# A change to a kernel

A Trainium2 kernel in Tile. Each change is traced through the code before it is run; then its result is given, and at the end why.

## The inputs

From the reference program:

~~~python
D_MODEL = 1024
BATCH = 1
SEQ = 1024
DEPTH = 4
N_MIXERS = 4
EPS = 1e-6
CONV_WIDTH = 1024
CONV_K = 3
FOX_HEADS = 8
FOX_HEAD_DIM = 128
FOX_WIDTH = FOX_HEADS * FOX_HEAD_DIM
Q_BLOCK = 128
GDN_HEADS = 8
GDN_HEAD_DIM = 128
GDN_WIDTH = GDN_HEADS * GDN_HEAD_DIM
GDN_CONV_K = 4
GDN_CHUNK = 64
SWA_HEADS = 16
SWA_KV_HEADS = 4
SWA_GROUP = SWA_HEADS // SWA_KV_HEADS
SWA_HEAD_DIM = 64
SWA_WIDTH = SWA_HEADS * SWA_HEAD_DIM
SWA_KV_WIDTH = SWA_KV_HEADS * SWA_HEAD_DIM
WINDOW = 128
ROPE_THETA = 10000.0
N_CONV_LAYERS = (DEPTH + 3) // 4
N_FOX_LAYERS = (DEPTH + 2) // 4
N_GDN_LAYERS = (DEPTH + 1) // 4
N_SWA_LAYERS = DEPTH // 4
kernel_name = "hybrid_interleaved_mixers"
_drawn_inputs = setup_inputs
def setup_inputs(seed: int = 0) -> dict:
    key = jax.random.key(seed)
    ks = jax.random.split(key, 24)
    f32 = jnp.float32
    D = D_MODEL
    def lin(k, shape):
        return jax.random.normal(k, shape, f32) * (shape[-2] ** -0.5)
    x = jax.random.normal(ks[0], (BATCH, SEQ, D), f32)
    offset = jax.random.randint(ks[1], (BATCH, 1), 0, 1024, dtype=jnp.int32)
    positions = offset + jnp.arange(SEQ, dtype=jnp.int32)[None, :]
    norm_w = 1.0 + 0.1 * jax.random.normal(ks[2], (DEPTH, D), f32)
    final_norm_w = 1.0 + 0.1 * jax.random.normal(ks[3], (D,), f32)
    conv_w_in = lin(ks[4], (N_CONV_LAYERS, D, 4 * CONV_WIDTH))
    conv_w_conv = jax.random.normal(ks[5], (N_CONV_LAYERS, CONV_K, CONV_WIDTH), f32) * (CONV_K ** -0.5)
    conv_w_out = lin(ks[6], (N_CONV_LAYERS, CONV_WIDTH, D))
    fox_w_in = lin(ks[7], (N_FOX_LAYERS, D, 4 * FOX_WIDTH + FOX_HEADS))
    fox_b_f = jax.random.uniform(ks[8], (N_FOX_LAYERS, FOX_HEADS), f32, 1.0, 5.0)
    fox_w_out = lin(ks[9], (N_FOX_LAYERS, FOX_WIDTH, D))
    gdn_w_in = lin(ks[10], (N_GDN_LAYERS, D, 4 * GDN_WIDTH + 2 * GDN_HEADS))
    gdn_w_conv = jax.random.normal(ks[11], (N_GDN_LAYERS, GDN_CONV_K, 3 * GDN_WIDTH), f32) * (GDN_CONV_K ** -0.5)
    gdn_a_log = jnp.log(jax.random.uniform(ks[12], (N_GDN_LAYERS, GDN_HEADS), f32, 1.0, 16.0))
    dt = jnp.exp(jax.random.uniform(ks[13], (N_GDN_LAYERS, GDN_HEADS), f32, math.log(1e-3), math.log(1e-1)))
    gdn_dt_bias = dt + jnp.log(-jnp.expm1(-dt))
    gdn_norm_w = 1.0 + 0.1 * jax.random.normal(ks[14], (N_GDN_LAYERS, GDN_HEAD_DIM), f32)
    gdn_w_out = lin(ks[15], (N_GDN_LAYERS, GDN_WIDTH, D))
    swa_w_in = lin(ks[16], (N_SWA_LAYERS, D, 2 * SWA_WIDTH + 2 * SWA_KV_WIDTH))
    swa_sinks = 0.5 * jax.random.normal(ks[17], (N_SWA_LAYERS, SWA_HEADS), f32)
    swa_w_out = lin(ks[18], (N_SWA_LAYERS, SWA_WIDTH, D))
    return {"x": x, "positions": positions, "norm_w": norm_w, "final_norm_w": final_norm_w,
            "conv_w_in": conv_w_in, "conv_w_conv": conv_w_conv, "conv_w_out": conv_w_out,
            "fox_w_in": fox_w_in, "fox_b_f": fox_b_f, "fox_w_out": fox_w_out,
            "gdn_w_in": gdn_w_in, "gdn_w_conv": gdn_w_conv, "gdn_a_log": gdn_a_log, "gdn_dt_bias": gdn_dt_bias,
            "gdn_norm_w": gdn_norm_w, "gdn_w_out": gdn_w_out,
            "swa_w_in": swa_w_in, "swa_sinks": swa_sinks, "swa_w_out": swa_w_out}
def setup_inputs(seed=0):
    import zlib
    import numpy as np
    out = dict(_drawn_inputs(seed))
    spreads = {}
    factors = {'swa_sinks': 22.402}
    for name, (base, spread) in spreads.items():
        noise = np.random.default_rng([zlib.crc32(name.encode()), seed]).standard_normal(out[name].shape)
        drawn = base * np.exp(spread * noise) if base else spread * noise
        out[name] = __import__('jax').numpy.asarray(drawn.astype(out[name].dtype))
    for name, factor in factors.items():
        out[name] = (out[name] * factor).astype(out[name].dtype)
    return out
~~~

## The kernel

This version passes the check below. Parts that the changes do not touch are left out, as marked.

~~~python
import itertools
import math
from contextlib import ExitStack
import numpy as np
import concourse.bass as bass
import concourse.tile as tile
from concourse import bass_utils, mybir
from concourse.masks import make_identity
from concourse._compat import with_exitstack
F32 = mybir.dt.float32
F32R = mybir.dt.float32r
I32 = mybir.dt.int32
# ... lines 13 to 17 left out
P = 128
D = 1024
S = 1024
NC_ = D // P
NH = 2
HT = S // NH
EPS = 1e-6
WB = 6
NB = 3
def finish(steps):
    while True:
        try:
            next(steps)
        except StopIteration as e:
            return e.value
class Core:
    def __init__(self, ctx, tc, a):
# ... lines 35 to 37 left out
        self.const = ec(tc.tile_pool(name="const", bufs=1))
        self.act = ec(tc.tile_pool(name="act", bufs=1))
        self.wp = ec(tc.tile_pool(name="wp", bufs=1))
        self.wk = ec(tc.tile_pool(name="wk", bufs=1))
        self.small = ec(tc.tile_pool(name="small", bufs=2))
        self.ps = ec(tc.tile_pool(name="ps", bufs=1, space=PSUM))
# ... lines 44 to 48 left out
        self.ident = self.const.tile([P, P], F32, name="ident")
# ... lines 50 to 54 left out
        nc.gpsimd.affine_select(out=self.cmask, in_=self.cmask, pattern=[[-1, P]], compare_op=ALU.is_ge,
                                fill=1e30, base=0, channel_multiplier=1)
        self.mhalf = self.const.tile([P, 8], F32, name="mhalf")
# ... lines 58 to 60 left out
    def params(self):
        nc, a = self.nc, self.a
        rows = [("norm_w", 4 * NC_), ("conv_w_conv", 3 * NC_), ("gdn_norm_w", 1), ("final_norm_w", NC_)]
        nr = sum(r for _, r in rows)
        prow = self.tmp("hf", 2)[:nr, :P]
        self.pcol, at = {}, 0
        for nm, r in rows:
            src = a[nm].flatten().rearrange("(r p) -> r p", p=P)
# ... lines 69 to 78 stand in the diff
    def psum(self, tag, bufs=None):
        n = {"pj": 3, "tr": 2}.get(tag, 1) if bufs is None else bufs
        return self.ps.tile([P, 512], F32, name="ps_" + tag, tag=tag, bufs=n)
    def load_w(self, src, cols=P, eng=None):
        return [self.load_wk(src[j * 512:(j + 1) * 512, :], cols, eng) for j in range(2)]
    def load_wk(self, src, cols, eng=None):
        nc = self.nc
        raw = self.wp.tile([P, 4, P], F32, name="wraw", bufs=3)
        nc.sync.dma_start(out=raw[:, :, :cols], in_=src.rearrange("(c p) n -> p c n", p=P))
        return self.split_w(raw, cols, eng)
    def split_w(self, raw, cols, eng=None):
        nc = self.nc
        hi = self.wp.tile([P, 4, P], F32R, name="whi", bufs=WB)
        lo = self.wp.tile([P, 4, P], F32R, name="wlo", bufs=WB)
# ... lines 93 to 95 left out
    def proj(self, w, half, m=P):
        return finish(self.proj_steps(w, half, m))
    def proj_steps(self, w, half, m=P, ps=None, cs=range(NC_)):
        nc = self.nc
        ps = self.psum("pj") if ps is None else ps
        for c in cs:
            hi, lo = w[c // 4]
            hi, lo = hi[:, c % 4, :m], lo[:, c % 4, :m]
            xhi, xlo = self.hhi[c][half], self.hlo[c][half]
            nc.tensor.matmul(ps[:m, :], hi, xhi, start=(c == 0), stop=False)
            nc.tensor.matmul(ps[:m, :], hi, xlo, start=False, stop=False)
            nc.tensor.matmul(ps[:m, :], lo, xhi, start=False, stop=(c == NC_ - 1))
            yield 64
        return ps
    def tmp(self, name, bufs=1):
        return self.wk.tile([P, HT], F32, name=name, tag=name, bufs=bufs)
    def gate2(self, w, c, half):
        finish(self.gate2_steps(w, c, half))
    def gate2_steps(self, w, c, half):
        nc = self.nc
        ps = yield from self.proj_steps(w, half)
        y = self.Y[c][half]
        nc.scalar.activation(y, ps, AF.Tanh, scale=0.5)
        nc.vector.scalar_tensor_tensor(y, y, 1.0, ps, op0=ALU.add, op1=ALU.mult)
    def split_y(self, c, half):
        nc = self.nc
        y = self.Y[c][half]
        nc.scalar.copy(self.hhi[c][half], y)
        nc.vector.tensor_tensor(self.hlo[c][half], y, self.hhi[c][half].bitcast(F32), op=ALU.subtract)
# ... lines 125 to 146 left out
    def start(self, layer, wsrc, st):
        nc = self.nc
        x = self.a["x"]
        self.pre = None
        self.xb = []
        for half in range(NH):
            ssq = self.small.tile([P, 4], F32, name="ssq")
            for b in range(4):
# ... lines 155 to 159 left out
                if b % 2:
                    nc.vector.tensor_tensor_reduce(jk, xt, xt, 1.0, 0.0, ALU.mult, ALU.add, ssq[:, b:b + 1])
                else:
                    nc.scalar.activation(jk, xt, AF.Square, accum_out=ssq[:, b:b + 1])
# ... lines 164 to 170 stand in the diff
                    t = self.Y[2 * b + q][half]
                    src = self.xb[half * 4 + b][:, q * 512:(q + 1) * 512]
                    if b % 2:
                        nc.scalar.mul(t, src, rs[:, b:b + 1])
                    else:
                        nc.vector.tensor_scalar(t, src, rs[:, b:b + 1], None, op0=ALU.mult)
            for c in range(NC_):
# ... lines 178 to 182 left out
                hi = self.hhi[c][half]
# ... lines 184 to 187 left out
        for half in range(NH):
# ... lines 189 to 194 left out
    def out_half(self, half, wload, nxt, last):
        nc = self.nc
        acc = self.tmp("acc")
# ... lines 198 to 207 stand in the diff
            if early:
                w, ps = early.pop(0)
                ps = yield from self.proj_steps(w, half, ps=ps, cs=(NC_ - 1,))
# ... lines 211 to 218 left out
            else:
                sq = self.tmp("hf", 2)
                nc.scalar.activation(sq, y, AF.Square)
# ... lines 222 to 228 stand in the diff
                    if b % 2:
# ... lines 230 to 241 stand in the diff
            for b in range(4):
                t0 = half * HT + b * P
# ... lines 244 to 252 left out
        pt = self.psum("tr") if b % 2 else self.psum("sc", 2)
# ... lines 254 to 256 left out
def layer_conv(k, out):
    nc = k.nc
    w_in = k.a["conv_w_in"][0]
    with k.tc.tile_pool(name="cv", bufs=2) as p:
        k.start(0, w_in[:, 1024:1024 + P], p)
        for f in range(NC_):
# ... lines 263 to 273 left out
            def one_c(h):
                ps = k.proj(w["c"], h)
                cs = p.tile([P, HT], F32, name="cs", bufs=2)
                nc.scalar.copy(cs, ps)
                return cs
            def one_v(h, cs):
# ... lines 280 to 284 left out
                nc.vector.scalar_tensor_tensor(t, u[:, 2 + h * HT:2 + (h + 1) * HT], taps[2], t, op0=ALU.mult, op1=ALU.add)
                return t
            def one_b(h, t):
                ps = k.proj(w["b"], h)
# ... lines 289 to 294 stand in the diff
            k.residual(f, p)
            cs = [one_c(h) for h in range(2)]
            t = [one_v(h, cs[h]) for h in range(2)]
            if f < NC_ - 1:
# ... lines 299 to 301 left out
                    one_z(h, t[h])
            else:
# ... lines 304 to 318 stand in the diff
            carry = None
            for h in range(NH):
                ps = k.proj(wf, h, 8)
# ... lines 322 to 327 left out
                nc.vector.scalar_tensor_tensor(xb, xb, 0.0, ab, op0=ALU.min, op1=ALU.subtract)
                cc = p.tile([P, HT], F32, name="lg", bufs=5)[0:8]
                nc.vector.tensor_tensor_scan(cc, k.ones[0:8, 0:1].broadcast_to([8, HT]), xb, 0.0 if carry is None else carry,
                                             op0=ALU.mult, op1=ALU.add)
# ... lines 332 to 372 stand in the diff
                    pq.append(fox_probs(k, p, i, qs, ks, c_b, c_m))
                ov = k.psum("ov")
                qw = 2 * P
                for kk in range(j + 1):
# ... lines 377 to 389 left out
                    hi = p.tile([P, HT], F32R, name="phi", bufs=2)
                    lo = p.tile([P, HT], F32R, name="plo", bufs=2)
                    nc.scalar.copy(hi[:, :at], pt[:, :at])
                    nc.vector.tensor_tensor(lo[:, :at], pt[:, :at], hi[:, :at].bitcast(F32), op=ALU.subtract)
                    for kb, off, w in offs:
                        vhi, vlo = vs[kb // 4]
                        ksl = slice((kb % 4) * P, (kb % 4 + 1) * P)
                        o = ov[:, qw - w:qw]
                        nc.tensor.matmul(o, vhi[:, ksl], hi[:, off:off + w], start=(kb == 0), stop=False)
                        nc.tensor.matmul(o, vhi[:, ksl], lo[:, off:off + w], start=False, stop=False)
                        nc.tensor.matmul(o, vlo[:, ksl], hi[:, off:off + w], start=False, stop=(kb == 2 * j + 1))
# ... lines 401 to 408 stand in the diff
    qsl = slice((i % 4) * P, (i % 4 + 1) * P)
    qhi, qlo = qhi[:, qsl], qlo[:, qsl]
    n = (i + 1) * P
    mx = k.small.tile([P, 4], F32, name="mx", bufs=6)
# ... lines 413 to 416 left out
    for k0 in range(0, n, HT):
        w = min(HT, n - k0)
        khi, klo = ks[k0 // HT]
        ps = k.psum("sc", 2)
# ... lines 421 to 466 left out
        nc.scalar.activation(s1, an, AF.Sin, scale=0.5)
        nc.vector.scalar_tensor_tensor(nn, an, -1.0, an, op0=ALU.mult, op1=ALU.max)
        nc.scalar.activation(nn, nn, AF.Sin, scale=-0.5, bias=hpi)
# ... lines 470 to 475 left out
def layer_swa(k, out):
    nc = k.nc
    w_in = k.a["swa_w_in"][0]
    with k.tc.tile_pool(name="sw", bufs=1) as p:
# ... lines 480 to 488 left out
        nc.gpsimd.affine_select(out=band[:, :P], in_=band[:, :P], pattern=[[1, P]], compare_op=ALU.is_gt,
                                fill=1e30, base=0, channel_multiplier=-1)
        nc.gpsimd.affine_select(out=band[:, P:], in_=band[:, P:], pattern=[[-1, P]], compare_op=ALU.is_ge,
                                fill=1e30, base=0, channel_multiplier=1)
# ... lines 493 to 507 left out
        def values(half):
            for b in range(4 * half, 4 * half + 4):
                ps = k.psum("pj")[:, :256]
                tok = slice((b % 4) * P, (b % 4 + 1) * P)
                for c in range(NC_):
                    xhi, xlo = k.hhi[c][half][:, tok], k.hlo[c][half][:, tok]
                    hi, lo = wv[c // 2][0][:, c % 2, :], wv[c // 2][1][:, c % 2, :]
                    nc.tensor.matmul(ps, xhi, hi, start=(c == 0), stop=False)
                    nc.tensor.matmul(ps, xhi, lo, start=False, stop=False)
                    nc.tensor.matmul(ps, xlo, hi, start=False, stop=(c == NC_ - 1))
                pv4 = ps.rearrange("p (v d) -> p v d", d=64)
                nc.scalar.mul(vv[b][:, :, 0:64], pv4, 0.5)
                nc.vector.scalar_tensor_tensor(vv[b][:, :, 64:128], pv4, 0.5, vv[b][:, :, 0:64].bitcast(F32),
                                               op0=ALU.mult, op1=ALU.subtract)
        def keys(w, h):
            ka[h] = yield from rope(w, h, 1.0)
# ... lines 524 to 553 left out
        wload = lambda c0: k.load_w(w_in[:, c0:c0 + P])
        ka, kk, qs, wz = {}, {}, {}, {}
        def window(g):
# ... lines 557 to 564 left out
            if n % 4 == 0:
                wk_ = wload(1024 + n // 4 * P)
                for h in range(NH):
                    yield from keys(wk_, h)
            wz[n] = wload(1536 + n * P)
            yield from k.gate2_steps(wz[n], n, 0)
# ... lines 571 to 579 stand in the diff
            nc.sync.dma_start(out=raw, in_=w_in[j * 256:(j + 1) * 256, 1280:1536].rearrange("(c p) n -> p c n", p=P))
            hi = k.wp.tile([P, 2, 256], F32R, name="whi", bufs=WB)
            lo = k.wp.tile([P, 2, 256], F32R, name="wlo", bufs=WB)
            nc.scalar.copy(hi, raw)
# ... lines 584 to 587 left out
        wz[0] = wload(1536)
        finish(k.gate2_steps(wz[0], 0, 0))
        wq[1] = wload(P)
        with k.tc.manual_schedule(engines={mybir.EngineType.PE}):
# ... lines 592 to 641 left out
    hs = slice((kv % 2) * 64, (kv % 2) * 64 + 64)
# ... lines 643 to 645 left out
    ps = k.psum("sc", 2).rearrange("p (u n) -> p u n", u=2)
# ... lines 647 to 655 left out
        at = 0
# ... lines 657 to 662 left out
        hd = 2 * g + u
# ... lines 664 to 674 left out
    pt = k.psum("tr")
# ... lines 676 to 678 left out
    hi = p.tile([P, HT], F32R, name="phi", bufs=2)
    lo = p.tile([P, HT], F32R, name="plo", bufs=2)
# ... lines 681 to 697 left out
class Gdn:
    def __init__(self, k, p):
        self.k, self.p = k, p
        nc = self.nc = k.nc
        self.w_in = k.a["gdn_w_in"][0]
# ... lines 703 to 720 stand in the diff
            src = self.w_in[j * 512:(j + 1) * 512, 4096:4112].rearrange("(c p) n -> p c n", p=P)
# ... lines 722 to 728 stand in the diff
        nc.vector.tensor_scalar(pc[32:40, 1:2], pc[32:40, 1:2], -1.0, None, op0=ALU.mult)
# ... lines 730 to 782 stand in the diff
        return finish(self.conv_steps(w, grp, h, name, bufs))
# ... lines 784 to 790 stand in the diff
            nc.vector.memset(cb[:, 0:3], 0.0)
            self.halo[grp] = p.tile([P, 3], F32, name="halo", bufs=3)
            nc.gpsimd.tensor_copy(self.halo[grp], cb[:, HT:HT + 3])
        else:
            nc.gpsimd.tensor_copy(cb[:, 0:3], self.halo[grp])
        u = p.tile([P, HT], F32, name="cu", bufs=2)
        nc.scalar.mul(u, ps, tap(3))
        for j, eng in ((2, nc.vector), (1, nc.vector), (0, nc.vector)):
# ... lines 799 to 803 left out
    def to_tokens(self, t):
        pt = self.k.psum("tr")
        for c in range(4):
            self.nc.tensor.transpose(pt[:, c * P:(c + 1) * P], t[:, c * P:(c + 1) * P], self.k.ident)
        return pt.rearrange("p (c d) -> p c d", d=P)
    def sumsq(self, pt, name):
        nc, p = self.nc, self.p
        ss = p.tile([P, 4], F32, name=name, bufs=3)
        for c in range(4):
# ... lines 813 to 861 stand in the diff
        lt = self.LT_d[hd][h].rearrange("j (c i) -> c j i", i=P)
        for q in range(4):
            at = (hd % 4) * 32 + h * 16 + q * 4
            qs = slice(32 * q, 32 * q + 32)
            self.nc.sync.dma_start(out=self.U[at:at + 4], in_=lt[:, qs, qs])
    def solve(self, b, U):
        p, nc = self.p, self.nc
        T = p.tile([P, 32, 32], F32, name="sT")
# ... lines 870 to 888 left out
    def advance(self, b, n):
        if b not in self.sol:
            self.sol[b] = self.solve(b, self.U)
        for _ in range(n):
            if next(self.sol[b], 0) == 0:
                break
    def loads(self, hd, h):
        k, p, nc = self.k, self.p, self.nc
        LT = p.tile([P, HT], F32, name="LT", bufs=3)
        nc.sync.dma_start(out=LT, in_=self.LT_d[hd][h])
        TT = p.tile([P, 4, P], F32, name="TT", bufs=NB)
        nc.gpsimd.memset(TT, 0.0)
        T1 = p.tile([P, 4, 64], F32, name="T1", bufs=1)
        nc.gpsimd.memset(T1, 0.0)
        base = (hd % 4) * 32 + h * 16
        for q in range(4):
            qs = slice(32 * q, 32 * q + 32)
            src = [self.T_d[hd // 4][t][base + q * 4:base + q * 4 + 4, :].rearrange("c (r n) -> r c n", n=32) for t in range(2)]
            nc.sync.dma_start(out=TT[qs, :, qs], in_=src[1])
            if q < 3:
                nc.sync.dma_start(out=T1[qs, :, 32:64] if q == 1 else T1[qs, :, 0:32], in_=src[0])
        kT = p.tile([P, HT], F32, name="kT", bufs=NB)
        nc.sync.dma_start(out=kT, in_=self.kT_d[hd][h])
        return LT, TT, T1, kT
    def merge(self, LT, TT, T1):
        k, p, nc = self.k, self.p, self.nc
        LT = LT.rearrange("p (c i) -> p c i", i=P)
        ps = k.psum("pj")
# ... lines 917 to 935 left out
        lo, up = slice(0, 64), slice(64, 128)
# ... lines 937 to 946 left out
    def wload(self, j, hd):
        if hd < 8:
            self.w[j] = self.k.load_w(self.w_in[:, j * 1024 + hd * P:j * 1024 + (hd + 1) * P])
    def prepare(self, hd, h):
        k, p, nc = self.k, self.p, self.nc
        hs = slice(h * HT, (h + 1) * HT)
        LT, TT, T1, kT = self.ahead.pop(0)
        E = p.tile([P, HT], F32, name="LT", bufs=3)
        nc.sync.dma_start(out=E, in_=self.E_d[hd][h])
        eg = p.tile([P, HT], F32, name="LT", bufs=3)
# ... lines 957 to 970 left out
        q = yield from mixed(self.conv_steps(self.w[0], hd, h, "qT", 2))
# ... lines 972 to 974 left out
        v = yield from self.conv_steps(self.w[2], 16 + hd, h, "cv", 2)
# ... lines 976 to 989 left out
        QK = p.tile([P, HT], F32, name="QK", bufs=2)
        nc.vector.tensor_tensor(QK, pq, E, op=ALU.mult)
        nc.gpsimd.tensor_tensor(q, q, eg, op=ALU.mult)
        self.vals.append((v, hd, h))
        self.prep[hd, h] = [kT, TT, q, sq, QK]
    def values(self):
        for v, hd, h in self.vals:
            vb = self.p.tile([P, 4, P], F32, name="vb", bufs=2)
            self.nc.vector.tensor_tensor(vb, self.to_tokens(v), self.colb(0, hd, h), op=ALU.mult)
            self.prep[hd, h].append(vb)
            yield 43
        self.vals = []
    def kd_load(self, n):
        if n < 64:
            kd = self.p.tile([P, P], F32, name="kd", bufs=3)
            self.nc.sync.dma_start(out=kd, in_=self.kd_d[n // 8][n // 4 % 2][:, (n % 4) * P:(n % 4 + 1) * P])
            self.kds.append(kd)
    def scan(self, hd, h):
        k, p, nc = self.k, self.p, self.nc
        kT, TT, qd, sq, QK, vb = self.prep.pop((hd, h))
# ... lines 1010 to 1067 left out
        def tail():
# ... lines 1069 to 1074 left out
        self.tail = tail
FILL = 1300
HOPS = 13
LAG = 5
# ... lines 1079 to 1110 stand in the diff
            for i in range(16):
                while len(g.prep.get((i // 2, i % 2), ())) < 6:
                    next(fill)
                for j, _ in enumerate(g.scan(i // 2, i % 2)):
# ... lines 1115 to 1122 left out
            for _ in range(3):
                next(out)
# ... lines 1125 to 1130 stand in the diff
def hybrid(ctx, tc, layers, *aps):
    a = dict(zip(_INS + ["rope_cols", "out"], aps))
# ... lines 1133 to 1153 stand in the diff
_OUTS = [((1, S, D), "float32")]
ALL = (0, 1, 2, 3)
def rope_cols():
    half = 32
# ... lines 1158 to 1160 left out
def kernel(**inputs):
# ... lines 1162 to 1165 left out
    for name in _INS:
        arr = np.ascontiguousarray(inputs[name])
        arrays[f"in_{name}_dram"] = arr
        args.append(nc.dram_tensor(f"in_{name}_dram", arr.shape, mybir.dt.from_np(arr.dtype), kind="ExternalInput").ap())
    cols = rope_cols()
    arrays["rope_cols_dram"] = cols
    args.append(nc.dram_tensor("rope_cols_dram", cols.shape, F32, kind="ExternalInput").ap())
    for i, (shape, dtype) in enumerate(_OUTS):
        args.append(nc.dram_tensor(f"out_{i}_dram", shape, mybir.dt.from_np(np.dtype(dtype)), kind="ExternalOutput").ap())
# ... lines 1175 to 1178 left out
~~~

## The check

Each version is built for the chip and then run in the instruction-level simulator with its race detector on. The run must end, and the outputs must be finite and agree with the reference within bounds. A version can fail by a data race, a semaphore race, a deadlock, NaN or inf, wrong values, a read of memory that it has not written, or a refusal by the build. The simulator fills memory that was never written with NaN and refuses most reads of bytes that still belong to an earlier tile. Tile gives a tile its slot at its first write; tiles of one tag take their slots in the order in which the code first writes them, while other ready work may be reordered; a deadlock over slots is found when the kernel is built.

## Change 1, to the kernel above

~~~diff
--- before.py
+++ after.py
@@ -69,10 +69,15 @@
             nc.sync.dma_start(out=prow[at:at + r, :], in_=src)
             self.pcol[nm] = at
             at += r
+        taps = self.tmp("hf", 2)[:96, :P]
+        nc.sync.dma_start(out=taps, in_=a["gdn_w_conv"].flatten().rearrange("(r p) -> r p", p=P))
         self.par = self.const.tile([P, nr], F32, name="par")
         pst = self.psum("tr")
         nc.tensor.transpose(pst[:, :nr], prow[:, :], self.ident[:nr, :nr])
         nc.vector.tensor_copy(self.par, pst[:, :nr])
+        self.taps = self.const.tile([P, 96], F32, name="taps")
+        nc.tensor.transpose(pst[:, 256:352], taps, self.ident[:96, :96])
+        nc.vector.tensor_scalar(self.taps, pst[:, 256:352], 0.5, None, op0=ALU.mult)
     def col(self, nm, i):
         j = self.pcol[nm] + i
         return self.par[:, j:j + 1]
@@ -164,7 +169,7 @@
                 self.xb.append(xt)
             if self.pre is None:
                 self.params()
-                self.pre = self.load_w(wsrc, eng=nc.vector)
+                self.pre = self.load_w(wsrc, eng=nc.vector) if wsrc is not None else ()
             rs = self.rstd_from(ssq, 4)
             for b in range(4):
                 for q in range(2):
@@ -198,10 +203,11 @@
         out = self.a["out"]
         ots = {}
         early = []
-        for fo in range(3):
+        for fo in range(0 if half else 3):
             w = wload(fo)
             early.append((w, (yield from self.proj_steps(w, half, cs=range(NC_ - 1)))))
-        yield 0
+        if early:
+            yield 0
         for fo in range(NC_):
             xr = self.tmp("xr", 2)
             nc.sync.dma_start(out=xr, in_=self.xd[fo][half])
@@ -222,7 +228,7 @@
                 nc.vector.tensor_tensor(acc, acc, sq, op=ALU.add)
             if last:
                 nc.scalar.mul(y, y, self.col("final_norm_w", fo))
-            if last and fo == 3:
+            if last and fo == 4:
                 for b in range(4):
                     ots[b] = self.fin.tile([P, D], F32, name="ot", bufs=8)
                     pt = self.out_rows(half, b, 0)
@@ -230,12 +236,15 @@
                         nc.scalar.copy(ots[b][:, 0:512], pt)
                     else:
                         nc.vector.tensor_copy(ots[b][:, 0:512], pt)
+        yield -3
         st = self.psum("ov")
         for b in range(4):
             nc.tensor.matmul(st[:, b:b + 1], acc[:, b * P:(b + 1) * P], self.ones[:, 0:1], start=True, stop=True)
         rs = self.rstd_from(st[:, 0:4], 4)
         if not last:
+            yield -4
             self.norm_half(nxt, half, rs, 0)
+            yield -3
             return
         pts = [self.out_rows(half, b, 1) for b in range(4)]
         for q in range(2):
@@ -289,6 +298,9 @@
                 nc.vector.tensor_tensor(t, ps, t, op=ALU.mult)
             def one_z(h, t):
                 ps = k.proj(w["z"], h)
+                if f == NC_ - 1:
+                    for c in range(f):
+                        k.split_y(c, h)
                 sz = p.tile([P, HT], F32, name="sz", bufs=2)
                 nc.scalar.activation(sz, ps, AF.Silu)
                 nc.vector.tensor_tensor(k.Y[f][h], t, sz, op=ALU.mult)
@@ -304,15 +316,45 @@
                 for h in range(2):
                     one_b(h, t[h])
                     one_z(h, t[h])
-                    for c in range(NC_):
-                        k.split_y(c, h)
+                    k.split_y(f, h)
+    yield
 def layer_fox(k, out):
     nc = k.nc
     w_in = k.a["fox_w_in"][0]
     sc = 1.0 / math.sqrt(128.0)
+    wload = lambda j, hd: k.load_w(w_in[:, j * 1024 + hd * P:j * 1024 + (hd + 1) * P])
     with k.tc.tile_pool(name="fx", bufs=1) as p:
+        def keys(w, h):
+            ps = yield from k.proj_steps(w, h)
+            hi = p.tile([P, HT], F32R, name="khi", bufs=3)
+            lo = p.tile([P, HT], F32R, name="klo", bufs=3)
+            nc.scalar.copy(hi, ps)
+            nc.vector.tensor_tensor(lo, ps, hi.bitcast(F32), op=ALU.subtract)
+            return hi, lo
+        def queries(w, h):
+            ps = yield from k.proj_steps(w, h)
+            hi = p.tile([P, HT], F32R, name="qhi", bufs=2)
+            lo = p.tile([P, HT], F32R, name="qlo", bufs=2)
+            nc.scalar.mul(hi, ps, -sc)
+            nc.vector.scalar_tensor_tensor(lo, ps, -sc, hi.bitcast(F32), op0=ALU.mult, op1=ALU.subtract)
+            return hi, lo
+        def values(w, h):
+            ps = yield from k.proj_steps(w, h)
+            vt = p.tile([P, HT], F32, name="vt", bufs=1)
+            nc.scalar.mul(vt, ps, 0.5)
+            pt = k.psum("tr")
+            for b in range(4):
+                nc.tensor.transpose(pt[:, b * P:(b + 1) * P], vt[:, b * P:(b + 1) * P], k.ident)
+            hi = p.tile([P, HT], F32R, name="vhi", bufs=3)
+            lo = p.tile([P, HT], F32R, name="vlo", bufs=3)
+            nc.scalar.copy(hi, pt)
+            nc.vector.tensor_tensor(lo, pt, hi.bitcast(F32), op=ALU.subtract)
+            return hi, lo
+        wk_, wq = wload(1, 0), wload(0, 0)
+        ks0 = [(yield from keys(wk_, 0))]
+        qs0 = [(yield from queries(wq, 0))]
         cd = k.dram.tile([8, S], F32, name="cd")
-        with k.tc.tile_pool(name="fg", bufs=1) as fg:
+        def gates(fg):
             wf = k.load_w(w_in[:, 4096:4104], 8)
             bf = fg.tile([8, 1], F32, name="bf")
             nc.sync.dma_start(out=bf, in_=k.a["fox_b_f"][0].rearrange("(h o) -> h o", o=1))
@@ -332,41 +374,28 @@
                 carry = cc[:, HT - 1:HT]
                 nc.sync.dma_start(out=cd[:, h * HT:(h + 1) * HT], in_=cc)
         for hd in range(8):
+            if hd == 0:
+                ks, qs = ks0, qs0
+                ks.append(finish(keys(wk_, 1)))
+                qs.append(finish(queries(wq, 1)))
+                with k.tc.tile_pool(name="fg", bufs=1) as fg:
+                    gates(fg)
+            else:
+                wk_, wq = wload(1, hd), wload(0, hd)
+                ks = [finish(keys(wk_, h)) for h in range(NH)]
+                qs = [finish(queries(wq, h)) for h in range(NH)]
             c_b = p.tile([P, S], F32, name="c_b", bufs=1)
             nc.sync.dma_start(out=c_b, in_=cd[hd:hd + 1, :].broadcast_to([P, S]))
             c_m = p.tile([P, 8, P], F32, name="c_m", bufs=1)
             nc.gpsimd.tensor_tensor(c_m, c_b.rearrange("p (b k) -> p b k", k=P),
                                     k.cmask.unsqueeze(1).broadcast_to([P, 8, P]), op=ALU.add)
-            qs, ks, vs = [], [], []
-            wq, wk_, wv, wz = (k.load_w(w_in[:, j * 1024 + hd * P:j * 1024 + (hd + 1) * P]) for j in range(4))
-            for h in range(NH):
-                ps = k.proj(wk_, h)
-                hi = p.tile([P, HT], F32R, name="khi", bufs=3)
-                lo = p.tile([P, HT], F32R, name="klo", bufs=3)
-                nc.scalar.copy(hi, ps)
-                nc.vector.tensor_tensor(lo, ps, hi.bitcast(F32), op=ALU.subtract)
-                ks.append((hi, lo))
-            for h in range(NH):
-                ps = k.proj(wq, h)
-                hi = p.tile([P, HT], F32R, name="qhi", bufs=2)
-                lo = p.tile([P, HT], F32R, name="qlo", bufs=2)
-                nc.scalar.mul(hi, ps, -sc)
-                nc.vector.scalar_tensor_tensor(lo, ps, -sc, hi.bitcast(F32), op0=ALU.mult, op1=ALU.subtract)
-                qs.append((hi, lo))
-            for h in range(NH):
-                ps = k.proj(wv, h)
-                vt = p.tile([P, HT], F32, name="vt", bufs=1)
-                nc.scalar.mul(vt, ps, 0.5)
-                pt = k.psum("tr")
-                for b in range(4):
-                    nc.tensor.transpose(pt[:, b * P:(b + 1) * P], vt[:, b * P:(b + 1) * P], k.ident)
-                hi = p.tile([P, HT], F32R, name="vhi", bufs=3)
-                lo = p.tile([P, HT], F32R, name="vlo", bufs=3)
-                nc.scalar.copy(hi, pt)
-                nc.vector.tensor_tensor(lo, pt, hi.bitcast(F32), op=ALU.subtract)
-                vs.append((hi, lo))
+            wv, wz = wload(2, hd), wload(3, hd)
+            vs = [finish(values(wv, h)) for h in range(NH)]
             for h in range(NH):
                 k.gate2(wz, hd, h)
+                if hd == 7:
+                    for c in range(7):
+                        k.split_y(c, h)
             for j in range(4):
                 pq = []
                 for i in (2 * j, 2 * j + 1):
@@ -401,8 +430,7 @@
                 y = k.Y[hd][j // 2][:, (j % 2) * 256:(j % 2) * 256 + 256]
                 nc.vector.tensor_tensor(y, y, ov[:, :qw], op=ALU.mult)
                 if hd == 7 and j % 2 == 1:
-                    for c in range(NC_):
-                        k.split_y(c, j // 2)
+                    k.split_y(7, j // 2)
 def fox_probs(k, p, i, qs, ks, c_b, c_m):
     nc = k.nc
     qhi, qlo = qs[i // 4]
@@ -571,9 +599,9 @@
         wk_ = wload(1024)
         wq = {0: wload(0)}
         for h in range(NH):
-            finish(keys(wk_, h))
+            yield from keys(wk_, h)
             split_keys(0, h)
-            finish(queries(wq[0], 0, h))
+            yield from queries(wq[0], 0, h)
         wv = []
         for j in range(4):
             raw = k.wp.tile([P, 2, 256], F32, name="wraw", bufs=3)
@@ -703,18 +731,12 @@
         dt = lambda nm: [[k.dram.tile([P, HT], F32, name=f"{nm}{hd}_{h}") for h in range(NH)] for hd in range(8)]
         self.kT_d, self.kd_d, self.E_d, self.LT_d = dt("gkT"), dt("gkd"), dt("gE"), dt("gLT")
         self.T_d = [[k.dram.tile([P, 32 * 32], F32, name=f"gT{b}_{t}") for t in range(2)] for b in range(2)]
-        rows = k.tmp("hf", 2)[:96, :P]
-        nc.sync.dma_start(out=rows, in_=k.a["gdn_w_conv"].flatten().rearrange("(r p) -> r p", p=P))
-        pt = k.psum("tr")
-        nc.tensor.transpose(pt[:, :96], rows, k.ident[:96, :96])
-        self.taps = p.tile([P, 96], F32, name="taps")
-        nc.vector.tensor_scalar(self.taps, pt[:, :96], 0.5, None, op0=ALU.mult)
         self.won = p.tile([P, 1], F32, name="won")
         nc.vector.tensor_scalar(self.won, k.col("gdn_norm_w", 0), 0.5, None, op0=ALU.mult)
         self.halo = {}
-    def gates(self):
+    def gate_setup(self):
         k, p, nc = self.k, self.p, self.nc
-        w = []
+        w = self.wg = []
         for j in range(2):
             raw = k.wp.tile([P, 4, P], F32, name="wraw", bufs=3)
             nc.vector.memset(raw[:, :, 8:32], 0.0)
@@ -722,7 +744,7 @@
             nc.sync.dma_start(out=raw[:, :, 0:8], in_=src[:, :, 0:8])
             nc.sync.dma_start(out=raw[:, :, 32:40], in_=src[:, :, 8:16])
             w.append(k.split_w(raw, 40))
-        pc = p.tile([40, 2], F32, name="pc")
+        pc = self.pc = p.tile([40, 2], F32, name="pc")
         nc.sync.dma_start(out=pc[32:40, 0:1], in_=k.a["gdn_dt_bias"][0].rearrange("(h o) -> h o", o=1))
         nc.sync.dma_start(out=pc[32:40, 1:2], in_=k.a["gdn_a_log"][0].rearrange("(h o) -> h o", o=1))
         nc.scalar.activation(pc[32:40, 1:2], pc[32:40, 1:2], AF.Exp)
@@ -730,53 +752,58 @@
         self.g_d, self.b_d, self.eg_d = (k.dram.tile([8, S], F32, name=n) for n in ("g_d", "b_d", "eg_d"))
         self.egl_d = k.dram.tile([8, 8], F32, name="egl_d")
         self.cols = []
+        self.egl = p.tile([P, 64], F32, name="egl")
+    def gates(self, h):
+        k, p, nc = self.k, self.p, self.nc
         A = slice(32, 40)
-        for h in range(NH):
-            hs = slice(h * HT, (h + 1) * HT)
-            ps = k.proj(w, h, 40)
-            R = p.tile([P, HT], F32, name="kT", bufs=NB)
-            nc.gpsimd.memset(R, 0.0)
-            nc.scalar.activation(R[0:8, :], ps[0:8, :], AF.Tanh, scale=0.5)
-            nc.vector.tensor_scalar(R[0:8, :], R[0:8, :], 0.5, 0.5, op0=ALU.mult, op1=ALU.add)
-            nc.sync.dma_start(out=self.b_d[:, hs], in_=R[0:8, :])
-            x, e, wt, q = (p.tile([P, HT], F32, name=n, bufs=m)[A] for n, m in (("cv", 2), ("cu", 2), ("LT", 3), ("qT", 2)))
-            nc.vector.tensor_scalar(x, ps[A, :], pc[A, 0:1], None, op0=ALU.add)
-            nc.vector.scalar_tensor_tensor(e, x, -1.0, x, op0=ALU.mult, op1=ALU.max)
-            nc.scalar.activation(e, e, AF.Exp, scale=-1.0)
-            nc.vector.tensor_scalar(wt, e, 1.0, None, op0=ALU.add)
-            nc.scalar.activation(q, wt, AF.Ln)
-            nc.vector.scalar_tensor_tensor(wt, wt, -1.0, e, op0=ALU.add, op1=ALU.subtract)
-            nc.scalar.activation(e, q, AF.Exp, scale=-1.0)
-            nc.vector.tensor_tensor(e, e, wt, op=ALU.mult)
-            nc.vector.scalar_tensor_tensor(x, x, 0.0, q, op0=ALU.max, op1=ALU.add)
-            nc.vector.tensor_tensor(x, x, e, op=ALU.subtract)
-            nc.vector.tensor_scalar(x, x, pc[A, 1:2], None, op0=ALU.mult)
-            keep = p.tile([P, HT], F32, name="qT", bufs=2)[A]
-            nc.vector.memset(keep, 1.0)
-            nc.vector.memset(keep.rearrange("p (c t) -> p c t", t=P)[:, :, 0:1], 0.0)
-            nc.vector.tensor_tensor_scan(R[A, :], keep, x, 0.0, op0=ALU.mult, op1=ALU.add)
-            G = R[A, :]
-            nc.sync.dma_start(out=self.g_d[:, hs], in_=G)
-            nc.scalar.activation(e, G, AF.Exp)
-            nc.sync.dma_start(out=self.eg_d[:, hs], in_=e)
-            el = k.small.tile([40, 4], F32, name="el")
-            e3 = e.rearrange("p (c t) -> p c t", t=P)
-            nc.vector.tensor_copy(el[A, :], e3[:, :, P - 1])
-            nc.sync.dma_start(out=self.egl_d[:, h * 4:(h + 1) * 4], in_=el[A, :])
-            nc.scalar.copy(q, R[0:8, :])
-            nc.vector.scalar_tensor_tensor(R[64:72, :], q, -1.0, e, op0=ALU.mult, op1=ALU.mult)
-            G3 = G.rearrange("p (c t) -> p c t", t=P)
-            nc.vector.tensor_tensor(x.rearrange("p (c t) -> p c t", t=P), G3[:, :, P - 1:P].broadcast_to([8, 4, P]), G3,
-                                    op=ALU.subtract)
-            nc.scalar.activation(R[96:104, :], x, AF.Exp)
-            pt = k.psum("tr")
-            for c in range(4):
-                nc.tensor.transpose(pt[:, c * P:(c + 1) * P], R[:, c * P:(c + 1) * P], k.ident)
-            cols = p.tile([P, 4, 4, 8], F32, name=f"cols{h}")
-            nc.vector.tensor_copy(cols, pt.rearrange("p (c a e) -> p c a e", a=4, e=32)[:, :, :, 0:8])
-            self.cols.append(cols)
-        self.egl = p.tile([P, 64], F32, name="egl")
-        nc.sync.dma_start(out=self.egl, in_=self.egl_d.rearrange("a b -> (a b)").partition_broadcast(P))
+        pc = self.pc
+        hs = slice(h * HT, (h + 1) * HT)
+        ps = yield from k.proj_steps(self.wg, h, 40)
+        R = p.tile([P, HT], F32, name="kT", bufs=NB)
+        nc.gpsimd.memset(R, 0.0)
+        nc.scalar.activation(R[0:8, :], ps[0:8, :], AF.Tanh, scale=0.5)
+        nc.vector.tensor_scalar(R[0:8, :], R[0:8, :], 0.5, 0.5, op0=ALU.mult, op1=ALU.add)
+        nc.sync.dma_start(out=self.b_d[:, hs], in_=R[0:8, :])
+        x, e, wt, q = (p.tile([P, HT], F32, name=n, bufs=m)[A] for n, m in (("cv", 2), ("cu", 2), ("LT", 3), ("qT", 2)))
+        nc.vector.tensor_scalar(x, ps[A, :], pc[A, 0:1], None, op0=ALU.add)
+        nc.vector.scalar_tensor_tensor(e, x, -1.0, x, op0=ALU.mult, op1=ALU.max)
+        nc.scalar.activation(e, e, AF.Exp, scale=-1.0)
+        nc.vector.tensor_scalar(wt, e, 1.0, None, op0=ALU.add)
+        nc.scalar.activation(q, wt, AF.Ln)
+        nc.vector.scalar_tensor_tensor(wt, wt, -1.0, e, op0=ALU.add, op1=ALU.subtract)
+        nc.scalar.activation(e, q, AF.Exp, scale=-1.0)
+        nc.vector.tensor_tensor(e, e, wt, op=ALU.mult)
+        nc.vector.scalar_tensor_tensor(x, x, 0.0, q, op0=ALU.max, op1=ALU.add)
+        nc.vector.tensor_tensor(x, x, e, op=ALU.subtract)
+        nc.vector.tensor_scalar(x, x, pc[A, 1:2], None, op0=ALU.mult)
+        keep = p.tile([P, HT], F32, name="qT", bufs=2)[A]
+        nc.vector.memset(keep, 1.0)
+        nc.vector.memset(keep.rearrange("p (c t) -> p c t", t=P)[:, :, 0:1], 0.0)
+        nc.vector.tensor_tensor_scan(R[A, :], keep, x, 0.0, op0=ALU.mult, op1=ALU.add)
+        G = R[A, :]
+        nc.sync.dma_start(out=self.g_d[:, hs], in_=G)
+        nc.scalar.activation(e, G, AF.Exp)
+        nc.sync.dma_start(out=self.eg_d[:, hs], in_=e)
+        el = k.small.tile([40, 4], F32, name="el")
+        e3 = e.rearrange("p (c t) -> p c t", t=P)
+        nc.vector.tensor_copy(el[A, :], e3[:, :, P - 1])
+        nc.sync.dma_start(out=self.egl_d[:, h * 4:(h + 1) * 4], in_=el[A, :])
+        nc.scalar.copy(q, R[0:8, :])
+        nc.vector.scalar_tensor_tensor(R[64:72, :], q, -1.0, e, op0=ALU.mult, op1=ALU.mult)
+        G3 = G.rearrange("p (c t) -> p c t", t=P)
+        nc.vector.tensor_tensor(x.rearrange("p (c t) -> p c t", t=P), G3[:, :, P - 1:P].broadcast_to([8, 4, P]), G3,
+                                op=ALU.subtract)
+        nc.scalar.activation(R[96:104, :], x, AF.Exp)
+        yield None
+        pt = k.psum("tr")
+        for c in range(4):
+            nc.tensor.transpose(pt[:, c * P:(c + 1) * P], R[:, c * P:(c + 1) * P], k.ident)
+        cols = p.tile([P, 4, 4, 8], F32, name=f"cols{h}")
+        nc.vector.tensor_copy(cols, pt.rearrange("p (c a e) -> p c a e", a=4, e=32)[:, :, :, 0:8])
+        self.cols.append(cols)
+        if h:
+            nc.sync.dma_start(out=self.egl, in_=self.egl_d.rearrange("a b -> (a b)").partition_broadcast(P))
+        yield None
     def colb(self, q, hd, h):
         return self.cols[h][:, :, q, hd].unsqueeze(2).broadcast_to([P, 4, P])
     def conv(self, w, grp, h, name, bufs):
@@ -784,7 +811,7 @@
     def conv_steps(self, w, grp, h, name, bufs):
         k, p, nc = self.k, self.p, self.nc
         ps = yield from k.proj_steps(w, h)
-        tap = lambda j: self.taps[:, j * 24 + grp:j * 24 + grp + 1]
+        tap = lambda j: k.taps[:, j * 24 + grp:j * 24 + grp + 1]
         cb = p.tile([P, HT + 3], F32, name="cb", bufs=2)
         nc.scalar.copy(cb[:, 3:], ps)
         if h == 0:
@@ -813,49 +840,50 @@
             jk = p.tile([P, P], F32, name="jk", bufs=1)
             nc.scalar.activation(jk, pt[:, c, :], AF.Square, accum_out=ss[:, c:c + 1])
         return ss
-    def keys(self, hd):
+    def keys(self, hd, h):
         k, p, nc = self.k, self.p, self.nc
-        w = k.load_w(self.w_in[:, 1024 + hd * P:1024 + (hd + 1) * P])
         b4 = lambda t: t.rearrange("p (c d) -> p c d", d=P)
-        for h in range(NH):
-            hs = slice(h * HT, (h + 1) * HT)
-            E = p.tile([P, HT], F32, name="TT", bufs=NB)
-            nc.sync.dma_start(out=E, in_=self.g_d[hd:hd + 1, hs].broadcast_to([P, HT]))
-            br = p.tile([P, HT], F32, name="qT", bufs=2)
-            nc.sync.dma_start(out=br, in_=self.b_d[hd:hd + 1, hs].broadcast_to([P, HT]))
-            for c in range(4):
-                cs = slice(c * P, (c + 1) * P)
-                nc.vector.tensor_scalar(E[:, cs], E[:, cs], self.cols[h][:, c, 1, hd:hd + 1], 0.0,
-                                        op0=ALU.subtract, op1=ALU.min)
-            nc.scalar.activation(E, E, AF.Exp)
-            nc.gpsimd.affine_select(out=b4(E), in_=b4(E), pattern=[[0, 4], [1, P]], compare_op=ALU.is_ge,
-                                    fill=0.0, base=0, channel_multiplier=-1)
-            nc.sync.dma_start(out=self.E_d[hd][h], in_=E)
-            nc.gpsimd.tensor_tensor(br, br, E, op=ALU.mult)
-            kr = self.conv(w, 8 + hd, h, "cv", 2)
-            pt = self.to_tokens(kr)
-            rk = self.sumsq(pt, "rk")
-            nc.vector.tensor_scalar(rk, rk, EPS, None, op0=ALU.add)
-            nc.gpsimd.tensor_tensor(rk, rk, k.mhalf[:, 0:4], op=ALU.pow)
-            kt = p.tile([P, 4, P], F32, name="QK", bufs=2)
-            nc.vector.tensor_tensor(kt, pt, rk.unsqueeze(2).broadcast_to([P, 4, P]), op=ALU.mult)
-            kd = p.tile([P, 4, P], F32, name="vb", bufs=2)
-            for c in range(4):
-                nc.scalar.mul(kd[:, c, :], kt[:, c, :], self.cols[h][:, c, 3, hd:hd + 1])
-            nc.sync.dma_start(out=self.kd_d[hd][h], in_=kd)
-            pk = self.to_tokens(kt.rearrange("p c d -> p (c d)"))
-            kT = p.tile([P, HT], F32, name="kT", bufs=NB)
-            nc.scalar.copy(kT, pk)
-            nc.sync.dma_start(out=self.kT_d[hd][h], in_=kT)
-            pa = k.psum("sc", 2)
-            for c in range(4):
-                cs = slice(c * P, (c + 1) * P)
-                nc.tensor.matmul(pa[:, cs], kT[:, cs], kT[:, cs], start=True, stop=True)
-            LT = p.tile([P, HT], F32, name="LT", bufs=3)
-            nc.vector.tensor_tensor(LT, pa, br, op=ALU.mult)
-            nc.sync.dma_start(out=self.LT_d[hd][h], in_=LT)
-            self.blocks(hd, h)
-            yield
+        hs = slice(h * HT, (h + 1) * HT)
+        kr = yield from self.conv_steps(self.w[1], 8 + hd, h, "cv", 2)
+        yield None
+        E = p.tile([P, HT], F32, name="TT", bufs=NB)
+        nc.sync.dma_start(out=E, in_=self.g_d[hd:hd + 1, hs].broadcast_to([P, HT]))
+        br = p.tile([P, HT], F32, name="qT", bufs=2)
+        nc.sync.dma_start(out=br, in_=self.b_d[hd:hd + 1, hs].broadcast_to([P, HT]))
+        pt = self.to_tokens(kr)
+        rk = self.sumsq(pt, "rk")
+        nc.vector.tensor_scalar(rk, rk, EPS, None, op0=ALU.add)
+        nc.gpsimd.tensor_tensor(rk, rk, k.mhalf[:, 0:4], op=ALU.pow)
+        kt = p.tile([P, 4, P], F32, name="QK", bufs=2)
+        nc.vector.tensor_tensor(kt, pt, rk.unsqueeze(2).broadcast_to([P, 4, P]), op=ALU.mult)
+        for c in range(4):
+            cs = slice(c * P, (c + 1) * P)
+            nc.vector.tensor_scalar(E[:, cs], E[:, cs], self.cols[h][:, c, 1, hd:hd + 1], 0.0,
+                                    op0=ALU.subtract, op1=ALU.min)
+        nc.scalar.activation(E, E, AF.Exp)
+        nc.gpsimd.affine_select(out=b4(E), in_=b4(E), pattern=[[0, 4], [1, P]], compare_op=ALU.is_ge,
+                                fill=0.0, base=0, channel_multiplier=-1)
+        nc.sync.dma_start(out=self.E_d[hd][h], in_=E)
+        nc.gpsimd.tensor_tensor(br, br, E, op=ALU.mult)
+        yield None
+        pk = self.to_tokens(kt.rearrange("p c d -> p (c d)"))
+        kT = p.tile([P, HT], F32, name="kT", bufs=NB)
+        nc.scalar.copy(kT, pk)
+        nc.sync.dma_start(out=self.kT_d[hd][h], in_=kT)
+        kd = p.tile([P, 4, P], F32, name="vb", bufs=2)
+        for c in range(4):
+            nc.scalar.mul(kd[:, c, :], kt[:, c, :], self.cols[h][:, c, 3, hd:hd + 1])
+        nc.sync.dma_start(out=self.kd_d[hd][h], in_=kd)
+        yield None
+        pa = k.psum("sc", 2)
+        for c in range(4):
+            cs = slice(c * P, (c + 1) * P)
+            nc.tensor.matmul(pa[:, cs], kT[:, cs], kT[:, cs], start=True, stop=True)
+        LT = p.tile([P, HT], F32, name="LT", bufs=3)
+        nc.vector.tensor_tensor(LT, pa, br, op=ALU.mult)
+        nc.sync.dma_start(out=self.LT_d[hd][h], in_=LT)
+        self.blocks(hd, h)
+        yield None
     def blocks(self, hd, h):
         if hd % 4 == 0 and h == 0:
             self.U = self.p.tile([P, 32, 32], F32, name="sU", bufs=2)
@@ -1079,32 +1107,67 @@
 def layer_gdn(k, out):
     with k.tc.tile_pool(name="gd", bufs=1) as p:
         g = Gdn(k, p)
-        g.prep, g.kds, g.ahead, g.w, g.vals, g.tail = {}, [], [], {}, [], None
-        g.gates()
+        g.prep, g.kds, g.ahead, g.w, g.vals, g.tail, g.sol = {}, [], [], {}, [], None, {}
         run = lambda it: [None for _ in it]
-        g.sol = {}
-        advance = g.advance
-        def gate(c):
-            g.wload(3, c)
-            for h in range(NH):
-                k.gate2(g.w[3], c, h)
-        for hd in range(4):
-            run(g.keys(hd))
-        advance(0, 1)
-        for hd in range(4, 8):
-            for h, _ in enumerate(g.keys(hd)):
-                advance(0, 16)
-                if hd < 7:
-                    gate((hd - 4) * 2 + h)
-        for j in (0, 2):
-            g.wload(j, 0)
-        g.ahead.append(g.loads(0, 0))
-        for n in range(2):
-            g.kd_load(n)
-        advance(1, 30)
-        gate(6)
-        gate(7)
+        zs = {}
+        def gate(c, h):
+            if c not in zs:
+                g.wload(3, c)
+                zs[c] = g.w[3]
+            yield from k.gate2_steps(zs[c], c, h)
+        yield from gate(0, 0)
+        half = gate(1, 0)
+        for _ in range(2):
+            yield next(half)
+        g.gate_setup()
         with k.tc.manual_schedule(engines={mybir.EngineType.PE}):
+            def take(it, n):
+                for _ in range(n):
+                    next(it, None)
+            other = gate(0, 1)
+            for _ in range(8):
+                take(half, 1)
+                take(other, 1)
+            take(half, 1)
+            take(other, 1)
+            gts = [g.gates(h) for h in range(NH)]
+            for it in gts:
+                take(it, 9)
+            zfill = itertools.chain(gate(1, 1), *(gate(c, h) for c in range(2, 8) for h in range(NH)))
+            before = None
+            for n in range(17):
+                cur = None
+                if n < 16:
+                    hd, h = n // 2, n % 2
+                    if h == 0:
+                        g.wload(1, hd)
+                    cur = g.keys(hd, h)
+                    take(cur, 3)
+                else:
+                    take(zfill, 3)
+                if before:
+                    take(before, 1)
+                if cur:
+                    take(cur, 6)
+                if n < 2:
+                    take(gts[n], 2)
+                take(zfill, 2)
+                if before:
+                    take(before, 1)
+                take(zfill, 3)
+                if before:
+                    take(before, 1)
+                take(zfill, 1 if n < 16 else 30)
+                if 8 <= n < 14:
+                    g.advance(0, 12)
+                before = cur
+                if n == 14:
+                    g.ahead.append(g.loads(0, 0))
+                    for j in range(2):
+                        g.kd_load(j)
+            for j in (0, 2):
+                g.wload(j, 0)
+            g.advance(1, 24)
             fill = itertools.chain(*(g.prepare(i // 2, i % 2) for i in range(16)),
                                    itertools.islice(out, 6), g.values(), out)
             done = 0
@@ -1125,6 +1188,7 @@
             run(g.tail())
             for c in range(7):
                 k.split_y(c, 1)
+    yield
 W_OUT = {0: "conv_w_out", 1: "fox_w_out", 2: "gdn_w_out", 3: "swa_w_out"}
 LAYERS = {0: layer_conv, 1: layer_fox, 2: layer_gdn, 3: layer_swa}
 @with_exitstack
@@ -1133,21 +1197,28 @@
     k = Core(ctx, tc, a)
     if layers[0] != 0:
         with tc.tile_pool(name="st", bufs=1) as p:
-            k.start(layers[0], a["conv_w_in"][0][:, 1024:1024 + P], p)
+            k.start(layers[0], None, p)
             for c in range(NC_):
                 k.residual(c, p)
     if 3 in layers and 0 not in layers:
         with tc.tile_pool(name="rt", bufs=1) as p:
             rope_tables(k, p)
+    outs, body = [], []
     for i, l in enumerate(layers):
         last = i == len(layers) - 1
         wload = lambda fo, l=l: k.load_w(a[W_OUT[l]][0, :, fo * P:(fo + 1) * P])
-        out = [k.out_half(half, wload, None if last else layers[i + 1], last) for half in range(NH)]
-        LAYERS[l](k, out[0])
-        if last:
+        outs.append([k.out_half(half, wload, None if last else layers[i + 1], last) for half in range(NH)])
+        body.append(LAYERS[l](k, outs[i][0]))
+    for i, (first, second) in enumerate(outs):
+        finish(body[i])
+        if i == len(layers) - 1:
             k.fin = ctx.enter_context(tc.tile_pool(name="fin", bufs=1))
-        for o in out:
-            finish(o)
+            body.append(iter(()))
+        with tc.manual_schedule(engines={mybir.EngineType.PE}):
+            for steps, other in ((first, second), (second, body[i + 1])):
+                for c in steps:
+                    for _ in range(-c):
+                        next(other, None)
 _INS = ["x", "positions", "norm_w", "final_norm_w", "conv_w_in", "conv_w_conv", "conv_w_out",
         "fox_w_in", "fox_b_f", "fox_w_out", "gdn_w_in", "gdn_w_conv", "gdn_a_log", "gdn_dt_bias",
         "gdn_norm_w", "gdn_w_out", "swa_w_in", "swa_sinks", "swa_w_out"]
~~~

### Trace

1. Hunks, in diff order.
   - `params`: a second "hf" tile `taps` (96 rows); const tile `self.taps` [P,96]; one "tr" bank holds both transposes, at columns 0:65 and 256:352.
   - `start`: `wsrc` may be None.
   - `out_half`: early projections only for half 0; yields -3, -4, -3; first output rows at `fo == 4`.
   - conv and fox: `split_y` of tiles 0..6 moves earlier.
   - fox: becomes a generator; `keys`, `queries`, `values`; the gates move behind the first keys.
   - swa: two `yield from`.
   - `Gdn`: taps removed; `gate_setup`, `gates(h)`, `keys(hd, h)` split into stages.
   - `layer_gdn`: loop of 17 trips under the manual PE order.
   - `hybrid`: layer i+1 starts inside the output projection of layer i.

2. Taps. `prow` has 32+24+1+8 = 65 rows, and `gdn_w_conv` gives 4*3072/128 = 96. "hf" has two slots, so both tiles live. Columns 256:352 lie inside 512 and do not overlap 0:65. The second transpose clears bits of the bank, not data, per the Trainium skill's PSUM page, and `self.par` needs no accumulation. VectorE's copy and the next transpose share a bank of one tile; Tile orders them. `k.taps[:, j * 24 + grp...]` reads the same layout as before, scaled by 0.5. The const pool grows by 384 bytes; the sum cannot be formed.

3. Are `hhi` tiles overwritten too early? In conv, `one_z` issues `k.proj(w["z"], h)` before `split_y(c, h)`. For h=0 the remaining work is `one_b(1)`, `one_z(1)`, which read half 1; `cs` was taken for both halves earlier. Y[0..6] are finished by f=7, and `k.split_y(f, h)` follows. In fox, `k.gate2(wz, hd, h)` is the last projection of half h, and Y[0..6] had their `ov` product in earlier heads. Tile 7 follows at j=1 and j=3. Every tile is split exactly once.

4. The driver. `range(-c)` is empty for 64 and 0. For a middle layer, 3+4+3 = 10 advances. `second` at half 1 skips early, so three advances give three chunks of fo=0, seven after -4, and the ninth passes into y and `acc`. `acc` has one slot: is it rewritten while the first half's sums need it? The matmuls `st[:, b:b + 1], acc` come after advance 3 and before advance 9, so the old readers precede the new first write in code order and PE order. `norm_half(nxt, 0)` writes half 0, while `second` reads `hhi[c][1]`. No conflict there.

5. The next body's ten advances. They begin after `first` is exhausted, so half 0 is normalized.
   - fox: eight for keys, then two chunks of queries; half 0 only.
   - gdn: `gate(0, 0)` yields eight; advance 9 ends it and gives `half`'s first chunk; advance 10 the second. `g.gate_setup()` and the inner `manual_schedule` come only at the eleventh, outside the driver's context. Y[0][0] is written after `norm_half` of half 0 is traced.
   - swa: keys then queries; the lines of `rope` are left out, but both name h=0 first.
   The `cv`, `fx` and `gd` pools close before their bodies' last `yield`, so the next layer's pool opens afterwards.

6. Last layer: `k.fin` is opened after `finish(body[3])`, and `body[4]` is an empty iterator. At `fo == 4` rows need Y[0..3], all scaled by then. How far swa drives `out` is left out; the first use of `k.fin` has only moved later.

7. fox weights. wk_ and wq hold 4 of 6 "whi" slots; `wf` takes the last two after both second halves are issued; `wv`, `wz` reuse released ones. `cd` is written by `gates(fg)` before `c_b` reads it, and for hd 0 `ks` has both halves by then.

8. gdn start. `half` has 6 chunks left plus its end: nine takes suffice. `other` needs 8+1 = 9 takes. Each `gates(h)` gets nine: eight chunks, then down to `yield None`. "kT" holds R0 and R1 in 2 of 3 slots; "qT" q0, keep0 are dead before q1, keep1; "cv" x0 and x1 are both dead after the last Exp, so kr(0) gets a slot.

9. Loop. n=0: `take(cur, 3)` and `take(cur, 6)` are nine, reaching the yield after the convolution; `take(gts[0], 2)` makes cols0. n=1: `before` stage 1 uses cols[0], present; gts[1] makes cols1 and loads `egl` from both halves; stages 2 and 3 finish keys(0,0). n=2 uses cols[1], present. kr(n) is read in trip n+1 before kr(n+1) is written, so two "cv" slots do. br(n) in "qT" is written and finally read in trip n+1. `self.w[1]` stays hd for both halves, since `wload(1, hd)` runs at h=0 only.

10. Fill count: 13 gates of 8 chunks need 104 advances plus the end. Trips 0..15 give 6 each, 96; trip 16 gives 3+2+3+30 = 38. All gates finish. "pj": one held by `cur`, one by `zfill`, a third free. "whi": at most w[1], one z pair and a fresh pair are open. No tile waits for a slot that a later instruction must free.

11. Does `solve` get the right U? `blocks(3, 1)` runs in trip 8, before `g.advance(0, 12)` there; `blocks(4, 0)` replaces `self.U` only in trip 9, and `solve(b, self.U)` binds at the first call. `advance(1, 24)` follows `blocks(7, 1)` of trip 16, with U1.

12. Is solve 0 complete at `g.loads(0, 0)` in trip 14? It gets 6*12 = 72 steps, where the old code gave up to 129 and `advance` breaks when exhausted. The body's yields are left out, so completeness cannot be settled from the page; no printed line shows 72 to be short. kT_d[0][0], LT_d[0][0] and kd_d[0][0] are written in trip 1.

13. Slots after trip 14: `loads` holds one each of "LT", "TT", "kT" and the single T1; keys(14) and keys(15) rotate through the other two. `prepare` pops `ahead` as before. Nothing blocks.

14. Weighing: no traced line gives a race, missing write or slot cycle. The riskiest new access is the read of `T_d[0]` in trip 14, resting on 72 solver steps; after it `acc` with one slot, closed by `st`'s matmuls preceding advance 9. Forecast: the version should pass, with an unwritten DRAM read as the main alternative.

Verdict before the run: it passes the check (chance of passing: 73 in 100).

### Result

The version passed the check.

## Why change 1 passed

A near version deadlocked:

~~~text
DeadlockException: Deadlock detected!
Tile sT_11544 (needed by I-11545, InstMemset from kernel.py::898) is waiting for a slot of tag 'sT' (without tag= or offset=, a tile's tag is its name) of pool 'gd' (bufs=1); all of that tag's slots are held by sT_10501.
Tile T1_11694 (needed by I-11695, InstMemset from kernel.py::930) is waiting for a slot of tag 'T1' (without tag= or offset=, a tile's tag is its name) of pool 'gd' (bufs=1); all of that tag's slots are held by T1_11310.
[cut]
~~~

From that version to this one:

~~~diff
--- before.py
+++ after.py
@@ -170,5 +170,5 @@
             if self.pre is None:
                 self.params()
-                self.pre = self.load_w(wsrc, eng=nc.vector)
+                self.pre = self.load_w(wsrc, eng=nc.vector) if wsrc is not None else ()
             rs = self.rstd_from(ssq, 4)
             for b in range(4):
@@ -1115,5 +1115,5 @@
                 g.wload(3, c)
                 zs[c] = g.w[3]
-            return k.gate2_steps(zs[c], c, h)
+            yield from k.gate2_steps(zs[c], c, h)
         yield from gate(0, 0)
         half = gate(1, 0)
@@ -1198,5 +1198,5 @@
     if layers[0] != 0:
         with tc.tile_pool(name="st", bufs=1) as p:
-            k.start(layers[0], a["conv_w_in"][0][:, 1024:1024 + P], p)
+            k.start(layers[0], None, p)
             for c in range(NC_):
                 k.residual(c, p)
~~~

The tightest place is the z weights. With `WB = 6`, tag "whi" has six slots and each `load_w` takes two. `zfill` unpacks every `gate(c, h)` for c from 2 to 7 at once. What keeps this safe is `yield from k.gate2_steps(zs[c], c, h)`: it makes `gate` a generator, so `g.wload(3, c)` runs only when the chain reaches that gate. Then at most w[1], one z pair and a fresh pair are open.

The near version's `return k.gate2_steps(zs[c], c, h)` made `gate` an ordinary function. Building `zfill` then issued six loads, twelve "whi" tiles, before `g.wload(1, 0)`, with z(1) still to be read. The manual PE order puts the convolution of `keys(0, 0)` before the first `take(zfill, 2)`. So w[1] waits behind the z tiles in the tag's first-write order, and z(1) is freed only by later matmuls: a cycle.

The message names `sT_11544` and `T1_11694` and is cut. They are likely waits further on, behind the stalled matmuls; the "whi" pair is not printed. The first-write order is the checker's stated rule; the eager call follows from the code. Tile found this while building, so nothing reached a chip.

The trace in hindsight. One line is false: step 5 says that the `fx` pool closes before its body's last `yield`. `layer_fox` has no `yield` after its `with`; its last one comes from `yield from queries(wq, 0)`, while the pool is open. The pool closes when `finish(body[i])` exhausts the body, so the step's conclusion stands. Step 10 decided it: recounted, 13 gates of 8 chunks are 104 advances, trips 0 to 15 give 96 and trip 16 gives 38, and "at most w[1], one z pair and a fresh pair" is six slots. It did not quote the `yield from` that makes those loads lazy, on which that count depends, and step 14 named other places as the riskiest. Step 12 rested on left-out lines: 6 trips of 12 are 72 advances against up to 129 before. The pass settles for the simulator that no unwritten `T_d[0]` was read. Step 6's doubt about how far the last layer drives `out`, and the step 9 count over the unprinted end of `conv_steps`, caused no failure either.

To carry over. When helpers that load weights are unpacked into a chain under a fixed PE order, check that each is a generator (`yield from`) and not a function returning one, and count the slots its eager loads would take before the next load that earlier matmuls need.
